# A change to a kernel

A Trainium2 kernel in Tile. Each change is traced through the code before it is run; then its result is given, and at the end why.

## The inputs

From the reference program:

~~~python
D_MODEL = 1024
BATCH = 1
SEQ = 256
DEPTH = 2
GRID_W = 64
CTX_LEN = 256
HEAD_DIM = 64
AXIS_DIM = HEAD_DIM // 2
ROPE_THETA = 10000.0
EPS = 1e-6
Q_BLOCK = 128
N_MOD = 6
GLA_HEADS = 4
GLA_DK = 64
GLA_DV = 128
GLA_GATE_RANK = 16
GLA_GATE_NORM = 16.0
GLA_CHUNK = 64
ATT_HEADS = 8
ATT_KV_HEADS = 2
SWA_HEADS = 16
SWA_KV_HEADS = 2
SWA_WINDOW = 128
MOE_GROUPS = 4
MOE_EXPERTS_PER_GROUP = 4
MOE_TOPK = 2
D_EXPERT = 256
EVEN_WIDTHS = (GLA_HEADS * GLA_DK, GLA_HEADS * GLA_DK, GLA_HEADS * GLA_DV, GLA_HEADS * GLA_DV,
               2 * GLA_GATE_RANK, ATT_HEADS * HEAD_DIM, ATT_KV_HEADS * HEAD_DIM, ATT_KV_HEADS * HEAD_DIM)
EVEN_IN = sum(EVEN_WIDTHS)
EVEN_MIX = GLA_HEADS * GLA_DV + ATT_HEADS * HEAD_DIM
ODD_Q = SWA_HEADS * HEAD_DIM
ODD_KV = SWA_KV_HEADS * HEAD_DIM
ODD_IN = ODD_Q + 2 * ODD_KV
ODD_MIX = ODD_Q
N_EVEN = (DEPTH + 1) // 2
N_ODD = DEPTH // 2
DEPTH_2 = 4
N_MIXERS = 4
RMS_EPS = 1e-6
NEG_INF = -1e30
TINY = 1e-30
A_HEADS = D_MODEL // HEAD_DIM
def setup_inputs(seed=0):
    out = dict(first_inputs(seed))
    for name, value in second_inputs(seed + 1).items():
        if name != "x":
            out[name + "_2"] = value
    return out
def setup_inputs(seed=0):
    import zlib
    import numpy as np
    out = dict(_drawn_inputs(seed))
    spreads = {}
    factors = {'norm_mix': 2.797,
     'gla_gate_b': 2.914,
     'gla_out_norm': 5.802,
     'att_q_norm': 8.0,
     'att_k_norm': 8.0,
     'swa_sink': 8.0,
     'swa_q_norm': 8.0,
     'swa_k_norm': 8.0,
     'router_group_b': 55.698,
     'router_expert_b': 18.489,
     'a_cmp_pos_k_2': 14.43,
     'b_sub_gain_2': 29.808,
     'norm_ffn': 3.551,
     'norm_post_2': 4.157}
    for name, (base, spread) in spreads.items():
        noise = np.random.default_rng([zlib.crc32(name.encode()), seed]).standard_normal(out[name].shape)
        drawn = base * np.exp(spread * noise) if base else spread * noise
        out[name] = jnp.asarray(drawn.astype(out[name].dtype))
    for name, factor in factors.items():
        out[name] = (out[name] * factor).astype(out[name].dtype)
    return out
~~~

## The kernel

This version passes the check below. Parts that the changes do not touch are left out, as marked.

~~~python
# ... lines 1 to 3 stand in the diff
import concourse.bass as bass
import concourse.bacc as bacc
import concourse.tile as tile
from concourse import mybir
F32 = mybir.dt.float32
F32R = mybir.dt.float32r
BF16 = mybir.dt.bfloat16
I32 = mybir.dt.int32
AF = mybir.ActivationFunctionType
ALU = mybir.AluOpType
PSUM = bass.MemoryType.PSUM
DRAM = bass.MemoryType.DRAM
S = 256
D = 1024
KT = 8
EPS = 1e-6
MASKED = -1e35
PATTERNS = ((128, 1), (512, 4), (2048, 16))
def alibi(n):
    return [float(np.float32(2.0 ** (-8.0 * (i + 1) / n))) for i in range(n)]
def constants():
    q = np.arange(128)
    groups = {}
    def group(name, **parts):
        off, at = 0, {}
        for n, a in parts.items():
            at[n] = (off, a.shape[1])
            off += a.shape[1]
        groups["k_" + name] = (np.concatenate([np.asarray(a, np.float32) for a in parts.values()], axis=1), at)
# ... lines 33 to 39 left out
    group("all", ident=np.eye(128), two=(q[:, None] % 32 == np.arange(2)[None, :]) * 1.0)
# ... lines 41 to 61 left out
    group("gla", upto=(q[:, None] <= q[None, :]) / 16.0, **{"from": (q[:, None] >= q[None, :]) / 16.0}, **lvs)
# ... lines 63 to 79 left out
class K:
    def __init__(self, ctx, tc, A, groups):
        self.tc, self.nc, self.A, self.groups = tc, tc.nc, A, groups
# ... lines 83 to 111 left out
    def c(self, name):
        return self.cs[name]
    def psum(self, tag, bufs):
        return self.ps.tile([128, 512], F32, name="ps_" + tag, tag=tag, bufs=bufs)
    def mm(self):
        return self.psum("mm", 2)
    def pss(self):
        return self.psum("s", 3)
    def pst(self):
        return self.psum("t", 2)
    def pso(self):
        return self.psum("o", 1)
    def columns(self, pool, names):
        nc = self.nc
        out = {}
        total = sum(ap.shape[0] for _, ap in names)
# ... lines 128 to 137 left out
        pt = self.pst()
        nc.tensor.transpose(pt[:, :128], rows, self.ident)
        cols = pool.tile([128, 128], F32, name="cols_" + names[0][0])
        nc.vector.tensor_copy(cols, pt[:, :128])
        self.cc_all = cols
        return {k: cols[:, r:r + n] for k, (r, n) in out.items()}
    def wload(self, src, kt=KT):
        n = src.shape[1]
        t = self.wraw.tile([128, 2048], F32, name="w", tag="w")
        v = t[:, :kt * n].rearrange("p (k n) -> p k n", k=kt)
        self.nc.sync.dma_start(v, src.rearrange("(k p) n -> p k n", p=128))
        return v
    def split(self, raw):
# ... lines 151 to 154 left out
        for i in range(0, kt, per):
# ... lines 156 to 158 left out
            nc.scalar.copy(hv, raw[:, i:i + c])
# ... lines 160 to 163 left out
    def wsplit(self, src, kt=KT):
        return self.split(self.wload(src, kt))
# ... lines 166 to 179 left out
    def rstd(self, pool, sq, n):
# ... lines 181 to 185 left out
        part = pool.tile([128, n], F32, name="st_part", tag="st_part")
        nc.vector.tensor_copy(part, p[:, :n])
        p2 = self.pst()
        nc.tensor.matmul(p2[:, :n], self.onesD, part, start=True, stop=True)
# ... lines 190 to 201 left out
    def pre(self, pool, h, gain):
# ... lines 203 to 210 left out
        for k in range(KT):
            nc.vector.scalar_tensor_tensor(u[:, k], h[:, k], gain[:, k:k + 1], r, op0=ALU.mult, op1=ALU.mult)
            nc.scalar.copy(uh[:, k], u[:, k])
# ... lines 214 to 231 left out
    def split_ps(self, hi, lo, p, scale=1.0):
        nc = self.nc
        if scale == 1.0:
            nc.scalar.copy(hi, p)
# ... lines 236 to 244 left out
    def softmax_causal(self, pool, ps, bias, e, mx, sm):
        nc = self.nc
        sb = pool.tile([128, 384], F32, name="sb", tag="sb")
        for t, (o, n) in enumerate(((0, 128), (128, 256))):
            nc.vector.tensor_tensor_reduce(sb[:, o:o + n], ps[:, t, :n], bias[:, o:o + n], scale=-1.0,
                                           scalar=3e38, op0=ALU.add, op1=ALU.min, accum_out=mx[:, t:t + 1])
        for t, (o, n) in enumerate(((0, 128), (128, 256))):
            nc.scalar.activation(e[:, o:o + n], sb[:, o:o + n], AF.Exp, bias=mx[:, t:t + 1], scale=-1.0,
                                 accum_out=sm[:, t:t + 1])
    def turn_causal(self, pool, a):
# ... lines 255 to 260 left out
        nc.scalar.copy(at, p[:, :384])
        return at
    def diff(self, h, gpre, gpost):
        nc, A = self.nc, self.A
# ... lines 265 to 268 left out
        with ExitStack() as ctx:
# ... lines 270 to 283 left out
            nc.scalar.dma_start(sg, A["b_sub_gain_2"][0].unsqueeze(1))
            nc.vector.tensor_scalar_mul(sg, sg, 1.0 - lam0)
            self.constant(pool, "causal")
            u, _ = self.pre(pool, h, gpre)
# ... lines 288 to 295 left out
            for c in range(4):
# ... lines 297 to 308 left out
                for m in range(2):
# ... lines 310 to 315 left out
                    for mp in range(2):
                        r = slice(64 * mp, 64 * mp + 64)
# ... lines 318 to 322 left out
                        self.softmax_causal(wk, pv, bias, e[:, mp], mx[:, 2 * mp:2 * mp + 2], sm[:, 2 * mp:2 * mp + 2])
# ... lines 324 to 336 left out
                    nc.scalar.copy(o[:, hd], po[:, :256])
            oh = pool.tile([128, KT, S], F32R, name="oh")
            ol = pool.tile([128, KT, S], F32R, name="ol")
            for c in range(4):
# ... lines 341 to 356 left out
                nc.scalar.copy(hv, ov)
                nc.vector.tensor_sub(ol[:, 2 * c:2 * c + 2].rearrange("p m n -> p (m n)"), ov, hv.bitcast(F32))
            self.out_proj(pool, h, oh, ol, w_out, gpost)
    def values(self, w_in, col, n, x, v):
        for c in range(n // 256):
            w = self.wsplit(w_in[:, col + 256 * c:col + 256 * c + 256])
# ... lines 363 to 366 left out
    def gate_split(self, wk, w_in, col, x, o, oh, ol):
        nc = self.nc
        for c in range(4):
            w = self.wsplit(w_in[:, col + 256 * c:col + 256 * c + 256])
# ... lines 371 to 379 left out
            nc.scalar.copy(hv, ov)
# ... lines 381 to 388 left out
    def dilated(self, h, gpre, gpost):
        nc, A = self.nc, self.A
# ... lines 391 to 393 left out
        with ExitStack() as ctx:
# ... lines 395 to 397 left out
            u, _ = self.pre(pool, h, gpre)
# ... lines 399 to 406 left out
            for hd in range(H):
# ... lines 408 to 427 left out
                nc.vector.tensor_sub(lse, lse, top[:, None, :].to_broadcast([128, G, 2]))
# ... lines 429 to 431 left out
                nc.vector.tensor_mul(sm, sm, top[:, None, :].to_broadcast([128, G, 2]))
# ... lines 433 to 447 left out
                nc.scalar.copy(o[:, 2 * hd:2 * hd + 2], po.rearrange("p (m n) -> p m n", m=2))
# ... lines 449 to 452 left out
    def stick(self, h, gpre, gpost):
        nc, A = self.nc, self.A
        w_in, w_out = A["d_w_in_2"][0], A["d_w_out_2"][0]
        with ExitStack() as ctx:
# ... lines 457 to 459 left out
            u, _ = self.pre(pool, h, gpre)
# ... lines 461 to 463 left out
            before = self.c("before")[:, None, :].to_broadcast([128, 2, 128])
            minus = self.c("minus")[:, None, :].to_broadcast([128, 2, 128])
# ... lines 466 to 468 left out
            for c in range(4):
# ... lines 470 to 476 left out
                for m in range(2):
                    po = self.pso()
                    for half in range(2):
# ... lines 480 to 484 left out
                        nc.scalar.copy(l, ps[:, :384])
# ... lines 486 to 504 left out
                    nc.scalar.copy(o[:, 2 * c + m], po[:, :256])
# ... lines 506 to 509 left out
    def nsa(self, h, gpre, gpost):
        nc, A = self.nc, self.A
        w_in, w_out = A["a_w_in_2"][0], A["a_w_out_2"][0]
        slopes = alibi(16)
        with ExitStack() as ctx:
# ... lines 515 to 530 left out
            for i, (key, base) in enumerate((("k", 1024), ("v", 1280))):
# ... lines 532 to 537 left out
                for half in range(2):
                    src = pv[64 * half:64 * half + 64]
                    nc.scalar.copy(k2[0:64, half::2, :], src)
                    nc.vector.tensor_copy(k2[64:128, half::2, 0:255], src[:, :, 1:256])
# ... lines 542 to 544 left out
                for g in range(4):
                    view = k2[:, g, :].rearrange("p (n j e) -> p j n e", j=8, e=2)
                    for hf in range(2):
                        nc.gpsimd.tensor_add(x[:, 8 * hf:8 * hf + 8, g, 0:15], view[:, :, hf:hf + 15, 0],
                                             pos[key][:, 8 * hf:8 * hf + 8].unsqueeze(2).to_broadcast([128, 8, 15]))
                X.append(x)
            ph = self.pss()
            for half in range(2):
                wv = [self.wload(A[n][0][1024 * half:1024 * half + 1024, :]) for n in ("a_cmp_w1_k_2", "a_cmp_w1_v_2")]
# ... lines 554 to 566 left out
            pt = self.pst()
            for f in range(2):
                nc.tensor.transpose(pt[:, 128 * f:128 * f + 128], hid[:, 128 * f:128 * f + 128], self.ident)
            hT = wk.tile([128, 2, 128], F32, name="hT", tag="bias")
            nc.vector.tensor_copy(hT, pt[:, :256].rearrange("p (f n) -> p f n", f=2))
# ... lines 572 to 590 left out
            for base, off in ((1536, 16 + S), (2048, 16)):
# ... lines 592 to 596 left out
                for half in range(2):
                    src = pv[64 * half:64 * half + 64]
                    for dst in range(2):
                        dp = slice(64 * dst, 64 * dst + 64)
                        hv, lv = KH[dp, half::2, off:off + S], KL[dp, half::2, off:off + S]
                        nc.scalar.copy(hv, src)
                        nc.vector.tensor_sub(lv, src, hv.bitcast(F32))
            self.values(w_in, 1792, 256, u, vsw[:, 0])
            self.values(w_in, 2304, 256, u, vsw[:, 1])
            wg = self.wload(w_in[:, 2560:2608])
# ... lines 607 to 616 left out
            for g in range(4):
# ... lines 618 to 624 left out
                for hh in range(4):
# ... lines 626 to 642 left out
                    sb = wk.tile([128, 384], F32, name="sbw", tag="sb")
                    for t, (of, pf, n) in enumerate(((0, 16, 128), (128, 160, 256))):
                        nc.vector.tensor_tensor_reduce(sb[:, of:of + n], ps[:, pf:pf + n], bias[:, of:of + n], scale=-1.0,
                                                       scalar=3e38, op0=ALU.add, op1=ALU.min,
                                                       accum_out=mx[:, 1, hh, t:t + 1])
                    for t, (of, n) in enumerate(((0, 128), (128, 256))):
                        nc.scalar.activation(e[:, 1, of:of + n], sb[:, of:of + n], AF.Exp, bias=mx[:, 1, hh, t:t + 1],
# ... lines 650 to 652 left out
                nc.vector.tensor_sub(sc, sc, cm.unsqueeze(3).to_broadcast([128, 2, 4, 16]))
                nc.scalar.activation(sc, sc, AF.Exp)
                nc.vector.tensor_mul(sc, sc, cmpm.unsqueeze(2).to_broadcast([128, 2, 4, 16]))
# ... lines 656 to 659 left out
                nc.vector.tensor_mul(sc, sc, cm.unsqueeze(3).to_broadcast([128, 2, 4, 16]))
# ... lines 661 to 668 left out
                for m in range(2):
# ... lines 670 to 683 left out
                    nc.scalar.copy(o[:, 2 * g + m], po[:, :256])
# ... lines 685 to 688 left out
    def start(self, pool):
        nc, A = self.nc, self.A
        self.x = self.res.tile([128, KT, S], F32, name="xT")
        self.cx = pool.tile([128, KT, S], F32, name="cxT")
        with self.pool("st", 2) as st:
            cc = self.columns(st, [("c", A["c"].rearrange("b (k p) -> (b k) p", p=128)),
                                   ("x", A["c_ctx"].rearrange("(k p) -> k p", p=128))])
            sg = st.tile([128, 16], F32, name="sg")
            both = self.cc_all
            self.sigmoid(sg, both[:, :16])
            self.cond = pool.tile([128, KT, 32], F32, name="cond")
            nc.gpsimd.memset(self.cond, 0.0)
            for i in range(2):
                nc.vector.tensor_mul(self.cond[:, :, i], both[:, 8 * i:8 * i + 8], sg[:, 8 * i:8 * i + 8])
            for src, dst in ((A["x"][0], self.x), (A["ctx"][0], self.cx)):
                for t in range(2):
                    row = st.tile([128, D], F32, name="row", tag="row")
                    nc.scalar.dma_start(row, src[128 * t:128 * t + 128, :])
                    for b in range(2):
                        p = self.pst()
                        for k in range(4):
                            c0 = 128 * (4 * b + k)
# ... lines 711 to 736 stand in the diff
    def modulate(self, pool, src, gs, shift, i, hi=None, lo=None, full=None):
        nc = self.nc
        sq = pool.tile([128, KT, S], F32, name="sq", tag="sq")
        for k in range(KT):
            nc.scalar.square(sq[:, k], src[:, k])
        r = self.rstd(pool, lambda k: sq[:, k], S)
        for k in range(KT):
            nc.vector.scalar_tensor_tensor(sq[:, k], src[:, k], gs[:, k, i:i + 1], r, op0=ALU.mult, op1=ALU.mult)
            b = shift[:, k, i:i + 1]
            if full is not None:
                nc.scalar.activation(full[:, k], sq[:, k], AF.Identity, bias=b)
            else:
                nc.scalar.activation(hi[:, k], sq[:, k], AF.Identity, bias=b)
                nc.vector.scalar_tensor_tensor(lo[:, k], sq[:, k], b, hi[:, k].bitcast(F32), op0=ALU.add, op1=ALU.subtract)
    def twice(self, pool, src, name):
        t = pool.tile([128, 1], F32, name=name)
        for hf in range(2):
            self.nc.scalar.dma_start(t[64 * hf:64 * hf + 64, :], src.unsqueeze(1))
        return t
    def norm_rope(self, wk, ps, n, gain, lat, tag):
        nc = self.nc
        sq = wk.tile([128, n], F32, name="nsq", tag="nsq", bufs=1)
# ... lines 759 to 767 left out
            nc.vector.stream_shuffle(sw, v, [(i + 16) % 32 for i in range(32)])
            nc.gpsimd.tensor_mul(sw, sw, self.c("sin"))
            nc.vector.tensor_mul(v, v, self.c("cos"))
            nc.vector.tensor_add(v, v, sw)
        return qn
    def dup_split(self, kn, KH, KL):
        nc = self.nc
        for g in range(2):
            src = slice(64 * g, 64 * g + 64)
            for dst in range(2):
                nc.scalar.copy(KH[64 * dst:64 * dst + 64, g], kn[src])
            for dst in range(2):
                nc.vector.tensor_sub(KL[64 * dst:64 * dst + 64, g], kn[src], KH[src, g].bitcast(F32))
    def turn(self, wk, a, kts):
        nc = self.nc
        at = wk.tile([128, kts, S], F32, name="atk", tag="atk")
        for b in range(kts // 2):
            p = self.pst()
            for j in range(2):
                kt = 2 * b + j
                for t in range(2):
                    o = 256 * j + 128 * t
                    nc.tensor.transpose(p[:, o:o + 128], a(t)[:, 128 * kt:128 * kt + 128], self.ident)
# ... lines 791 to 804 stand in the diff
                hl = hp.tile([128, KT, 512], F32R, name="hl")
                u = (hh, hl)
                with self.pool("em", 1) as tp:
                    for i, src in ((1, self.cx), (0, self.x)):
                        sl = slice(256 * i, 256 * i + 256)
# ... lines 810 to 817 stand in the diff
                ol = op.tile([128, KT, 512], F32R, name="ol")
                for k in (4, 5, 6, 7, 0, 1, 2, 3):
                    nc.scalar.copy(oh[:, k], o[:, k])
                    nc.vector.tensor_sub(ol[:, k], o[:, k], oh[:, k].bitcast(F32))
                for c in range(4):
                    w = self.wsplit(w_out[:, 256 * c:256 * c + 256])
                    for m in range(2):
                        k = 2 * c + m
                        p = self.mm()
                        self.gemm_cm(p, w, m, (oh, ol))
                        for i, dst in ((0, self.x), (1, self.cx)):
                            nc.vector.scalar_tensor_tensor(dst[:, k], p[:, 256 * i:256 * i + 256], gate[:, k, i:i + 1],
                                                           dst[:, k], op0=ALU.mult, op1=ALU.add)
    def even_attention(self, w_in, u, o):
        nc, A = self.nc, self.A
        with ExitStack() as ctx:
            pool = ctx.enter_context(self.pool("ea", 1))
            wk = ctx.enter_context(self.pool("ew", 2))
            self.constant(pool, "rope")
            gq = self.twice(pool, A["att_q_norm"][0], "gq")
            gk = self.twice(pool, A["att_k_norm"][0], "gk")
            KH = pool.tile([128, 2, 512], F32R, name="KH")
            KL = pool.tile([128, 2, 512], F32R, name="KL")
# ... lines 841 to 851 left out
            for c in range(2):
                w = self.wsplit(w_in[:, 1568 + 256 * c:1568 + 256 * c + 256])
                for m in range(2):
# ... lines 855 to 862 left out
                    for st, key0, kts in ((0, 0, 4), (1, 256, 2)):
                        po = self.pso()
                        for half in range(2):
                            r = slice(64 * half, 64 * half + 64)
                            n = 128 * kts
                            e = wk.tile([128, 2, n], F32, name="e", tag="e")
                            mx = wk.tile([128, 2], F32, name="mx", tag="mx")
                            sm = wk.tile([128, 2], F32, name="sm", tag="sm")
                            for t in range(2):
                                ts = slice(256 * st + 128 * t, 256 * st + 128 * t + 128)
                                ps = self.pss()
                                self.scores(ps[:, :n], qh[r, ts], ql[r, ts], KH[r, g, key0:], KL[r, g, key0:])
                                nc.vector.tensor_reduce(mx[:, t:t + 1], ps[:, :n], axis=mybir.AxisListType.X, op=ALU.max,
                                                        negate=True)
                                nc.scalar.activation(e[:, t], ps[:, :n], AF.Exp, bias=mx[:, t:t + 1],
                                                     accum_out=sm[:, t:t + 1])
                            nc.vector.reciprocal(sm, sm)
                            for t in range(2):
                                nc.vector.tensor_scalar(e[:, t], e[:, t], sm[:, t:t + 1], None, op0=ALU.mult)
                            at = self.turn(wk, lambda t: e[:, t], kts)
                            for kt in range(kts):
                                nc.tensor.matmul(po[r, :256], v[:, key0 // 128 + kt, 64 * g:64 * g + 64], at[:, kt],
# ... lines 885 to 890 stand in the diff
        self.constant(pool, "gla")
        with self.pool("gi", 2) as wk:
            for dst, base, sc in ((QD, 0, 0.125), (KD, 256, 1.0)):
                w = self.wsplit(w_in[:, base:base + 256])
# ... lines 895 to 900 stand in the diff
                        nc.vector.tensor_scalar_mul(dst[64:128, 2 * m + half], src, sc)
            gw = wk.tile([33, 512], F32, name="gw", bufs=1)
            nc.vector.memset(gw, 0.0)
            for z in range(2):
                nc.scalar.dma_start(gw[16 * z:16 * z + 16, 256 * z:256 * z + 256], A["gla_gate_w"][0, z])
            nc.scalar.dma_start(gw[32:33, :], A["gla_gate_b"].rearrange("l z c -> l (z c)"))
            lr = wk.tile([33, 512], F32, name="lr", bufs=1)
            nc.vector.memset(lr[32:33, :], 1.0)
            w = self.wsplit(w_in[:, 1536:1568])
            p = self.mm()
            self.gemm(p[:32, :], lambda k: w[0][k], lambda k: w[1][k], lambda k: u[0][:, k], lambda k: u[1][:, k])
            nc.vector.tensor_copy(lr[:32, :], p[:32, :])
            self.B = pool.tile([128, H, 512], F32, name="B")
            for t in range(4):
                p = self.pss()
                nc.tensor.matmul(p, lr[:, 128 * t:128 * t + 128], gw, start=True, stop=True)
                z = wk.tile([128, 512], F32, name="gz", tag="gz")
                nc.scalar.copy(z, p)
                G = wk.tile([128, 512], F32, name="G", tag="G")
                nc.vector.scalar_tensor_tensor(G, z, -1.0, z, op0=ALU.mult, op1=ALU.min)
                nc.scalar.activation(G, G, AF.Exp)
                nc.scalar.activation(G, G, AF.Ln, bias=1.0)
                nc.vector.scalar_tensor_tensor(G, z, 0.0, G, op0=ALU.min, op1=ALU.subtract)
                p = self.pss()
                for hd in range(H):
                    for z in range(2):
                        c0 = 256 * z + 64 * hd
# ... lines 928 to 933 stand in the diff
                for b in range(2):
                    p = self.mm()
                    for t in range(2):
                        self.gemm_tm(p[:, 256 * t:256 * t + 256], w, 2 * b + t, u)
                    nc.vector.tensor_copy(self.gv[:, 2 * b:2 * b + 2, 256 * c:256 * c + 256],
                                          p.rearrange("p (t n) -> p t n", t=2))
            self.sr = pool.tile([128, H, 512], F32, name="sr")
            for c in range(2):
                w = self.wsplit(w_in[:, 1024 + 256 * c:1280 + 256 * c])
                for m in range(2):
                    p = self.mm()
                    self.gemm_cm(p, w, m, u)
                    sr = self.sr[:, 2 * c + m]
                    self.sigmoid(sr, p)
                    nc.vector.tensor_mul(sr, sr, p)
    def gla(self, QD, KD, o):
        nc, A = self.nc, self.A
        B, v = self.B, self.gv
        with ExitStack() as ctx:
            pool = ctx.enter_context(self.pool("g1", 1))
            wk = ctx.enter_context(self.pool("g2", 2))
            gain = pool.tile([128, 1], F32, name="glan")
            nc.scalar.dma_start(gain, A["gla_out_norm"][0].unsqueeze(1))
# ... lines 957 to 959 left out
            for hp in range(2):
                hs = slice(2 * hp, 2 * hp + 2)
                state = None
                for st in (1, 0):
                    state = self.gla_pair(wk, zeroed, B[:, hs], QD[:, hs], KD[:, hs], v, hp, st, state, o)
# ... lines 965 to 973 left out
    def gla_pair(self, wk, zeroed, B, QD, KD, v, hp, st, state, o):
        nc = self.nc
        sl = slice(256 * st, 256 * st + 256)
        Bs, Qs, Ks = B[:, :, sl], QD[:, :, sl], KD[:, :, sl]
# ... lines 978 to 983 left out
        for z in range(2):
# ... lines 985 to 987 left out
            nc.vector.tensor_sub(E2[r].rearrange("p h (t n) -> p h t n", t=2),
                                 edge[r].unsqueeze(3).to_broadcast([64, 2, 2, 128]), b4)
# ... lines 990 to 992 left out
        for z in range(2):
# ... lines 994 to 998 left out
            nc.scalar.copy(AT[:, z, :, 128 * (1 - z):128 * (1 - z) + 128], p[:, :256].rearrange("p (h n) -> p h n", h=2))
        if st == 1:
            for z in range(2):
                r = slice(64 * z, 64 * z + 64)
                part = E2[r, :, 128 * z:128 * z + 128]
                nc.vector.tensor_mul(part, part, edge[r, :, 1 - z:2 - z].to_broadcast([64, 2, 128]))
# ... lines 1005 to 1010 left out
            nc.scalar.copy(kt, p.rearrange("p (t h n) -> p t h n", t=2, h=2))
# ... lines 1012 to 1016 left out
            left = wk.tile([128, 2, 128], F32, name="left", tag="left")
            nc.vector.tensor_copy(left, p[:, :256].rearrange("p (h n) -> p h n", h=2))
        else:
            left = None
            for z in range(2):
                r = slice(64 * z, 64 * z + 64)
                part = E1[r, :, 128 * (1 - z):128 * (1 - z) + 128]
                nc.vector.tensor_mul(part, part, edge[r, :, z:z + 1].to_broadcast([64, 2, 128]))
        for li, lv in enumerate((64, 32, 16, 8, 4, 2, 1, 0)):
            if lv:
                nb = S // (2 * lv)
                w2 = 2 * lv
                d = wk.tile([128, 2, S], F32, name="d", tag="d")
                blocks = Bs.rearrange("p h (b n) -> p h b n", n=w2)
                nc.vector.tensor_sub(d.rearrange("p h (b n) -> p h b n", n=w2), blocks,
                                     blocks[:, :, :, lv - 1:lv].to_broadcast([128, 2, nb, w2]))
                nc.scalar.activation(d, d, AF.Abs)
                nc.scalar.activation(d, d, AF.Exp, scale=-1.0)
                xq = zeroed[li]
                xk = wk.tile([128, 2, S], F32, name="xk", tag="xk")
                for z in range(2):
                    r = slice(64 * z, 64 * z + 64)
                    ns = slice(lv, w2) if z == 0 else slice(0, lv)
# ... lines 1040 to 1045 stand in the diff
                for hd in range(2):
                    a, b = (xk[:, hd, ts], xq[:, hd, ts]) if lv else (Ks[:, hd, ts], Qs[:, hd, ts])
                    nc.tensor.matmul(p[:, 256 * t + 128 * hd:256 * t + 128 * hd + 128], a, b, start=True, stop=True)
            for t in range(2):
                dst = AT[:, t, :, 128 * t:128 * t + 128]
                pv = p[:, 256 * t:256 * t + 256].rearrange("p (h n) -> p h n", h=2)
                if li == 0:
                    nc.scalar.copy(dst, pv)
                else:
                    mk = self.c(f"lv{lv}" if lv else "ident").bitcast(I32)
                    nc.vector.copy_predicated(dst, mk[:, None, :].to_broadcast([128, 2, 128]), pv)
        for hd in range(2):
            po = self.pso()
            vs = slice(256 * hp + 128 * hd, 256 * hp + 128 * hd + 128)
            for t in range(2):
                nc.tensor.matmul(po[:, :256], v[:, 2 * st + t, vs], AT[:, t, hd], start=t == 0, stop=t == 1 and st == 1)
            if st == 0:
                nc.tensor.matmul(po[:, :256], state[:, hd], E1[:, hd], start=False, stop=True)
            nc.scalar.copy(o[:, 2 * hp + hd, sl], po[:, :256])
        return left
    def odd(self, gs, shift, gate):
        nc, A = self.nc, self.A
        w_in, w_out = A["od_w_in"][0], A["od_w_out"][0]
        with ExitStack() as ctx:
# ... lines 1070 to 1077 left out
            nc.scalar.dma_start(sink, A["swa_sink"].to_broadcast([128, 16]))
# ... lines 1079 to 1085 left out
            with ExitStack() as c1:
# ... lines 1087 to 1090 left out
                with self.pool("om", 1) as tp:
                    for i, src in ((1, self.cx), (0, self.x)):
                        sl = slice(256 * i, 256 * i + 256)
                        self.modulate(tp, src, gs, shift, i, hi=hh[:, :, sl], lo=hl[:, :, sl])
# ... lines 1095 to 1104 left out
                for c in range(4):
                    g = c // 2
                    w = self.wsplit(w_in[:, 256 * c:256 * c + 256])
                    for m in range(2):
# ... lines 1109 to 1116 left out
                        for half in range(2):
                            hd = 2 * b + half
                            r = slice(64 * half, 64 * half + 64)
                            e = wk.tile([128, 2, 512], F32, name="e", tag="e")
                            mx = wk.tile([128, 2], F32, name="mx", tag="mx")
                            sm = wk.tile([128, 2], F32, name="sm", tag="sm")
                            for t in range(2):
                                ts = slice(128 * t, 128 * t + 128)
                                ps = self.pss()
                                self.scores(ps, qh[r, ts], ql[r, ts], KH[r, g], KL[r, g])
                                nc.vector.tensor_tensor_reduce(e[:, t], ps, win[:, t], scale=-1.0,
                                                               scalar=nsink[:, hd:hd + 1], op0=ALU.add, op1=ALU.min,
                                                               accum_out=mx[:, t:t + 1])
                                nc.scalar.activation(e[:, t], e[:, t], AF.Exp, bias=mx[:, t:t + 1], scale=-1.0,
                                                     accum_out=sm[:, t:t + 1])
                            es = wk.tile([128, 2], F32, name="es", tag="es")
                            nc.scalar.activation(es, mx, AF.Exp, bias=sink[:, hd:hd + 1])
                            nc.vector.tensor_add(sm, sm, es)
                            nc.vector.reciprocal(sm, sm)
                            for t in range(2):
                                nc.vector.tensor_scalar(e[:, t], e[:, t], sm[:, t:t + 1], None, op0=ALU.mult)
                            at = self.turn(wk, lambda t: e[:, t], 4)
                            for kt in range(4):
# ... lines 1140 to 1145 stand in the diff
                for m in range(2):
                    k = 2 * c + m
                    pm = p[:, 256 * m:256 * m + 256]
                    self.gemm_cm(pm, w, m, (oh, ol))
                    nc.vector.scalar_tensor_tensor(self.x[:, k], pm, gate[:, k, 0:1], self.x[:, k], op0=ALU.mult, op1=ALU.add)
    def first_of(self, out, a, top, desc):
        nc = self.nc
        shape = list(a.shape)
        nc.vector.tensor_tensor(out, a, top.unsqueeze(2).to_broadcast(shape), op=ALU.is_equal)
        nc.vector.tensor_mul(out, out, desc[:, None, :].to_broadcast(shape))
        nc.vector.tensor_reduce(top, out, axis=mybir.AxisListType.X, op=ALU.max)
        nc.vector.tensor_tensor(out, out, top.unsqueeze(2).to_broadcast(shape), op=ALU.is_equal)
    def moe_setup(self, pool, layer, T, dp):
        nc, A = self.nc, self.A
        r = {}
        r["w"] = pool.tile([128, KT, 20], F32, name=f"rw{layer}")
        nc.scalar.dma_start(r["w"][:, :, 0:4], A["router_group_w"][layer].rearrange("(k p) n -> p k n", p=128))
        nc.scalar.dma_start(r["w"][:, :, 4:20], A["router_expert_w"][layer].rearrange("(k p) n -> p k n", p=128))
        r["b"] = pool.tile([128, 20], F32, name=f"rb{layer}")
        nc.scalar.dma_start(r["b"][:, 0:4], A["router_group_b"][layer:layer + 1, :].to_broadcast([128, 4]))
        nc.scalar.dma_start(r["b"][:, 4:20], A["router_expert_b"][layer:layer + 1, :].to_broadcast([128, 16]))
        N = 128 * T
# ... lines 1168 to 1171 left out
    def moe(self, layer, r, srcs, gs, shift, gate, C):
        nc, A = self.nc, self.A
# ... lines 1174 to 1176 left out
        with ExitStack() as ctx:
# ... lines 1178 to 1191 left out
            with ExitStack() as c1:
# ... lines 1193 to 1195 left out
                nc.vector.tensor_copy(val[:, :, :, 0:3], self.c("token").rearrange("p (t c) -> p t c", t=4)[:, :T, None, :]
                                      .to_broadcast([128, T, 16, 3]))
                h = hp.tile([128, KT, N], F32, name="h")
                for n, (src, i) in enumerate(srcs):
                    self.modulate(hp, src, gs, shift, i, full=h[:, :, 256 * n:256 * n + 256])
# ... lines 1201 to 1206 left out
                nc.vector.tensor_add(lg, pl[:, :20 * T].rearrange("p (t n) -> p t n", t=T),
                                     r["b"][:, None, :].to_broadcast([128, T, 20]))
# ... lines 1209 to 1212 left out
                nc.vector.tensor_sub(ge, gl, top.unsqueeze(2).to_broadcast([128, T, 4]))
# ... lines 1214 to 1218 left out
                nc.vector.tensor_add(es.rearrange("p t (g e) -> p t g e", g=4), e4, og.unsqueeze(3).to_broadcast([128, T, 4, 4]))
# ... lines 1220 to 1242 left out
                for t in range(T):
                    hot = sm.tile([128, 16, C], BF16, name=f"hot{t}")
                    nc.vector.tensor_tensor(hot, pos[:, t].unsqueeze(2).to_broadcast([128, 16, C]),
                                      self.c("iota")[:, None, :C].to_broadcast([128, 16, C]), op=ALU.is_equal)
# ... lines 1247 to 1273 left out
                for t in range(T):
                    row = wk.tile([128, D], F32, name="row", tag="row")
                    for b in range(2):
# ... lines 1277 to 1279 left out
                        nc.scalar.copy(row[:, 512 * b:512 * b + 512], p)
# ... lines 1281 to 1284 left out
            for e in range(17):
                nxt = None
                if e < 16:
# ... lines 1288 to 1290 left out
                    ws = [self.wload(wgt[j][e], kt=(8, 8, 2)[j]) for j in range(3)]
# ... lines 1292 to 1300 left out
            for n, (src, i) in enumerate(srcs):
                for tt in range(2):
# ... lines 1303 to 1310 left out
                    for b in range(2):
# ... lines 1312 to 1317 left out
                        for k in range(4):
                            kk = 4 * b + k
                            dst = src[:, kk, 128 * tt:128 * tt + 128]
                            nc.vector.scalar_tensor_tensor(dst, p[:, 128 * k:128 * k + 128], gate[:, kk, i:i + 1], dst,
                                                           op0=ALU.mult, op1=ALU.add)
    def up128(self, wk, xg, ws):
        nc = self.nc
        xt = wk.tile([128, KT, 128], F32, name="xt", tag="xt")
        for b in range(2):
# ... lines 1327 to 1330 left out
            eng = nc.scalar.copy if b else nc.vector.tensor_copy
# ... lines 1332 to 1340 left out
        pt = self.pso()
        for f in range(2):
            nc.tensor.transpose(pt[:, 128 * f:128 * f + 128], hid[:, 128 * f:128 * f + 128], self.ident)
        ht = wk.tile([128, 2, 128], F32, name="ht", tag="ht")
        nc.vector.tensor_copy(ht, pt[:, :256].rearrange("p (f n) -> p f n", f=2))
        return ht
    def down128(self, wk, ht, w):
        nc = self.nc
        y = wk.tile([128, D], F32, name="y", tag="y")
        for j in range(2):
# ... lines 1351 to 1354 left out
            eng = nc.scalar.copy if j else nc.vector.tensor_copy
            eng(y[:, cs], p)
        return y
    def up64(self, wk, xg, ws):
# ... lines 1359 to 1363 left out
        nc.scalar.copy(xt, p.rearrange("p (k n) -> p k n", k=KT))
# ... lines 1365 to 1374 left out
        pt = self.pso()
        for f in range(2):
            nc.tensor.transpose(pt[:, 64 * f:64 * f + 64], hid[:, 128 * f:128 * f + 128], self.ident[:64, :64])
        ht = wk.tile([128, 2, 64], F32, name="ht", tag="ht")
        nc.vector.tensor_copy(ht, pt[:, :128].rearrange("p (f n) -> p f n", f=2))
        return ht
    def down64(self, wk, ht, w):
# ... lines 1382 to 1387 left out
        nc.scalar.copy(y[:, :512], p[:64])
        nc.vector.tensor_copy(y[:, 512:], p[64:])
        return y
    def moe_rest(self, r, T, C, wgt, rk, m, o2):
# ... lines 1392 to 1396 left out
        with ExitStack() as ctx:
# ... lines 1398 to 1402 left out
            nc.vector.scalar_tensor_tensor(slot, rk, 16.0, self.c("up")[:, None, :].to_broadcast([128, T, 16]),
# ... lines 1404 to 1468 left out
    def finish(self, out):
        nc = self.nc
        with self.pool("fin", 2) as pool:
            for t in range(2):
                row = pool.tile([128, D], F32, name="orow", tag="orow")
                for b in range(2):
                    p = self.pst()
                    for k in range(4):
                        nc.tensor.transpose(p[:, 128 * k:128 * k + 128], self.x[:, 4 * b + k, 128 * t:128 * t + 128], self.ident)
                    eng = nc.scalar.copy if b else nc.vector.tensor_copy
                    eng(row[:, 512 * b:512 * b + 512], p)
                    nc.sync.dma_start(out[128 * t:128 * t + 128, 512 * b:512 * b + 512], row[:, 512 * b:512 * b + 512])
    def program(self, out):
        A = self.A
        C0, C1 = 128, 64
        with ExitStack() as ctx:
            pool = ctx.enter_context(self.pool("blk1", 1))
            dp = ctx.enter_context(self.tc.tile_pool(name="dr", bufs=1, space=DRAM))
            mp = ctx.enter_context(self.pool("mp", 2))
            self.start(pool)
            per = lambda n: A[n].rearrange("l (k p) -> (l k) p", p=128)
            g = self.columns(self.const, [("mix", per("norm_mix")), ("ffn", per("norm_ffn")),
                                          ("pre", per("norm_pre_2")), ("post", per("norm_post_2"))])
            mb = self.columns(pool, [("mb", per("mod_b"))])["mb"]
# ... lines 1493 to 1511 stand in the diff
        for i, mixer in enumerate((self.nsa, self.diff, self.dilated, self.stick)):
            mixer(self.x, g["pre"][:, 8 * i:8 * i + 8], g["post"][:, 8 * i:8 * i + 8])
        self.finish(out)
_INPUTS = ("x", "c", "ctx", "c_ctx", "mod_w", "mod_b", "norm_mix", "norm_ffn", "ev_w_in", "ev_w_out", "gla_gate_w",
           "gla_gate_b", "gla_out_norm", "att_q_norm", "att_k_norm", "od_w_in", "od_w_out", "swa_sink", "swa_q_norm",
           "swa_k_norm", "router_group_w", "router_group_b", "router_expert_w", "router_expert_b", "exp_w_gate",
           "exp_w_up", "exp_w_down", "norm_pre_2", "norm_post_2", "a_w_in_2", "a_w_out_2", "a_cmp_pos_k_2",
           "a_cmp_pos_v_2", "a_cmp_w1_k_2", "a_cmp_w2_k_2", "a_cmp_w1_v_2", "a_cmp_w2_v_2", "b_w_in_2", "b_w_out_2",
           "b_lambda_2", "b_sub_gain_2", "c_w_in_2", "c_w_out_2", "d_w_in_2", "d_w_out_2")
def kernel(**inputs):
    from concourse.bass_utils import run_bass_kernel_spmd
    groups = constants()
    arrays = {n: np.ascontiguousarray(np.asarray(inputs[n])) for n in _INPUTS}
    arrays.update({n: np.ascontiguousarray(a) for n, (a, _) in groups.items()})
# ... lines 1526 to 1532 stand in the diff
        nc.finalize()
    r = run_bass_kernel_spmd(nc, [arrays], core_ids=[0])
    return r.results[0]["out_0_dram"]
~~~

## The check

Each version is built for the chip and then run in the instruction-level simulator with its race detector on. The run must end, and the outputs must be finite and agree with the reference within bounds. A version can fail by a data race, a semaphore race, a deadlock, NaN or inf, wrong values, a read of memory that it has not written, or a refusal by the build. The simulator fills memory that was never written with NaN and refuses most reads of bytes that still belong to an earlier tile. Tile gives a tile its slot at its first write; tiles of one tag take their slots in the order in which the code first writes them, while other ready work may be reordered; a deadlock over slots is found when the kernel is built.

## Change 1, to the kernel above

~~~diff
--- before.py
+++ after.py
@@ -1,3 +1,4 @@
+import itertools
 import math
 from contextlib import ExitStack
 import numpy as np
@@ -711,26 +712,28 @@
                             nc.tensor.transpose(p[:, 128 * k:128 * k + 128], row[:, c0:c0 + 128], self.ident)
                         nc.vector.tensor_copy(dst[:, 4 * b:4 * b + 4, 128 * t:128 * t + 128],
                                               p.rearrange("p (k n) -> p k n", k=4))
-    def mod(self, pool, i, mod, mb, part):
-        nc = self.nc
-        src = self.A["mod_w"][i]
-        pt = self.psum("o", 1)
-        for hf in range(2):
+    def mod_steps(self, pool, i, mod, mb, part, after=None):
+        nc = self.nc
+        for c in range(4):
+            col = 1024 * part + 256 * c
+            w = self.wload(self.A["mod_w"][i][:, col:col + 256])
             p = self.mm()
-            for c in range(2):
-                col = 1024 * part + 512 * hf + 256 * c
-                w = self.wload(src[:, col:col + 256])
-                for k in range(KT):
-                    j = 32 * (k % 4)
-                    nc.tensor.matmul(p[j:j + 32, 256 * c:256 * c + 256], self.cond[:, k], w[:, k],
-                                     start=k < 4, stop=k >= 4)
-            sb = pool.tile([128, 512], F32, name="modp", tag="modp")
-            nc.scalar.copy(sb, p)
-            for m in range(4):
-                k = 4 * hf + m
-                nc.tensor.matmul(pt[:, 2 * k:2 * k + 2], sb[:, 128 * m:128 * m + 128], self.c("two"), start=True, stop=True)
-        nc.vector.tensor_add(mod[:, part], pt[:, :16].rearrange("p (k i) -> p k i", i=2),
-                             mb[:, 8 * part:8 * part + 8].unsqueeze(2).to_broadcast([128, KT, 2]))
+            for k in range(KT):
+                j = 32 * (k % 4)
+                nc.tensor.matmul(p[j:j + 32, :256], self.cond[:, k], w[:, k], start=k < 4, stop=k >= 4)
+            sb = pool.tile([128, 256], F32, name="modp", tag="modp")
+            nc.scalar.copy(sb, p[:, :256])
+            for m in range(2):
+                nc.tensor.matmul(p[:, 256 + 2 * m:258 + 2 * m], sb[:, 128 * m:128 * m + 128], self.c("two"), start=True, stop=True)
+            k = 8 * part + 2 * c
+            nc.vector.tensor_add(mod[:, part, 2 * c:2 * c + 2], p[:, 256:260].rearrange("p (k i) -> p k i", i=2),
+                                 mb[:, k:k + 2].unsqueeze(2).to_broadcast([128, 2, 2]))
+            if c == 3 and after:
+                after()
+            yield
+    def tick(self, n=1):
+        for _ in range(n):
+            next(self.beside, None)
     def mod_gain(self, out, mod, scale, gain):
         self.nc.vector.scalar_tensor_tensor(out, mod[:, scale], 1.0, gain.unsqueeze(2).to_broadcast([128, KT, 2]),
                                             op0=ALU.add, op1=ALU.mult)
@@ -791,14 +794,12 @@
             eng = nc.scalar.copy if b == 0 else nc.vector.tensor_copy
             eng(at[:, 2 * b:2 * b + 2], p.rearrange("p (k n) -> p k n", k=2))
         return at
-    def even(self, gs, shift, gate, fill):
+    def even(self, gs, shift, gate):
         nc, A = self.nc, self.A
         w_in, w_out = A["ev_w_in"][0], A["ev_w_out"][0]
         with ExitStack() as ctx:
             oo = ctx.enter_context(self.pool("e0", 1))
             o = oo.tile([128, KT, 512], F32, name="o")
-            QD = oo.tile([128, 4, 512], F32, name="QD")
-            KD = oo.tile([128, 4, 512], F32, name="KD")
             with ExitStack() as c1:
                 hp = c1.enter_context(self.pool("eh", 1, "right"))
                 hh = hp.tile([128, KT, 512], F32R, name="hh")
@@ -810,8 +811,9 @@
                         self.modulate(tp, src, gs, shift, i, hi=hh[:, :, sl], lo=hl[:, :, sl])
                 self.even_attention(w_in, u, o)
                 e1 = ctx.enter_context(self.pool("e1", 1))
+                QD = e1.tile([128, 4, 512], F32, name="QD")
+                KD = e1.tile([128, 4, 512], F32, name="KD")
                 self.gla_in(e1, w_in, u, QD, KD)
-            fill()
             self.gla(QD, KD, o)
             with self.pool("eo", 1) as op:
                 oh = op.tile([128, KT, 512], F32R, name="oh")
@@ -885,6 +887,7 @@
                                                  start=kt == 0, stop=kt == kts - 1)
                         sl = slice(256 * st, 256 * st + 256)
                         nc.scalar.copy(o[:, 4 + b, sl], po[:, :256])
+                        self.tick()
     def gla_in(self, pool, w_in, u, QD, KD):
         nc, A = self.nc, self.A
         H = 4
@@ -895,6 +898,7 @@
                 for m in range(2):
                     p = self.mm()
                     self.gemm_cm(p, w, m, u)
+                    self.tick()
                     for half in range(2):
                         src = p[64 * half:64 * half + 64]
                         nc.scalar.mul(dst[0:64, 2 * m + half], src, sc)
@@ -928,6 +932,7 @@
                         nc.tensor.matmul(p[64 * z:64 * z + 64, 128 * hd:128 * hd + 128], G[:, c0:c0 + 64],
                                          self.c(("upto", "from")[z]), start=True, stop=True)
                 nc.vector.tensor_copy(self.B[:, :, 128 * t:128 * t + 128], p.rearrange("p (h n) -> p h n", h=H))
+                self.tick()
             self.gv = pool.tile([128, 4, 512], F32, name="gv")
             for c in range(2):
                 w = self.wsplit(w_in[:, 512 + 256 * c:768 + 256 * c])
@@ -1040,6 +1045,8 @@
                     cut = lambda a: a[r].rearrange("p h (b n) -> p h b n", n=w2)[:, :, :, ns]
                     nc.vector.tensor_mul(cut(xq), cut(d), cut(Qs))
                 nc.gpsimd.tensor_mul(xk, d, Ks)
+            if li % 2 == 0:
+                self.tick()
             p = self.pss()
             for t in range(2):
                 ts = slice(128 * t, 128 * t + 128)
@@ -1140,6 +1147,7 @@
                                 nc.tensor.matmul(po[r, :256], v[:, kt, 64 * g:64 * g + 64], at[:, kt],
                                                  start=kt == 0, stop=kt == 3)
                         self.split_ps(oh[:, b], ol[:, b], po[:, :256])
+                        self.tick()
             for c in range(4):
                 w = self.wsplit(w_out[:, 256 * c:256 * c + 256])
                 p = self.mm()
@@ -1493,19 +1501,15 @@
             mods = [pool.tile([128, 6, KT, 2], F32, name=f"mod{i}") for i in range(2)]
             gsm = [pool.tile([128, KT, 2], F32, name=f"gsm{i}") for i in range(2)]
             gsf = [pool.tile([128, KT, 2], F32, name=f"gsf{i}") for i in range(2)]
-            def mod(i, parts):
+            def steps(i, parts):
+                after = {1: lambda: self.mod_gain(gsm[i], mods[i], 1, g["mix"][:, 8 * i:8 * i + 8]),
+                         4: lambda: self.mod_gain(gsf[i], mods[i], 4, g["ffn"][:, 8 * i:8 * i + 8])}
                 for p in parts:
-                    self.mod(mp, i, mods[i], mb[:, 48 * i:48 * i + 48], p)
-                    if p == 1:
-                        self.mod_gain(gsm[i], mods[i], 1, g["mix"][:, 8 * i:8 * i + 8])
-                    if p == 4:
-                        self.mod_gain(gsf[i], mods[i], 4, g["ffn"][:, 8 * i:8 * i + 8])
-            mod(0, (0, 1))
+                    yield from self.mod_steps(mp, i, mods[i], mb[:, 48 * i:48 * i + 48], p, after.get(p))
+            self.beside = itertools.chain(steps(0, (1, 0, 2, 4, 3, 5)), steps(1, (1, 0, 2, 4, 3, 5)))
+            self.tick(8)
             moe = [self.moe_setup(pool, 0, 4, dp), self.moe_setup(pool, 1, 2, dp)]
-            def fill():
-                mod(0, (2, 3, 4, 5))
-                mod(1, range(6))
-            self.even(gsm[0], mods[0][:, 0], mods[0][:, 2], fill)
+            self.even(gsm[0], mods[0][:, 0], mods[0][:, 2])
             self.moe(0, moe[0], [(self.x, 0), (self.cx, 1)], gsf[0], mods[0][:, 3], mods[0][:, 5], C0)
             self.odd(gsm[1], mods[1][:, 0], mods[1][:, 2])
             self.moe(1, moe[1], [(self.x, 0)], gsf[1], mods[1][:, 3], mods[1][:, 5], C1)
@@ -1526,7 +1530,7 @@
     nc = bacc.Bacc("TRN2", target_bir_lowering=False, num_devices=1)
     A = {n: nc.dram_tensor(n, a.shape, mybir.dt.from_np(a.dtype), kind="ExternalInput").ap() for n, a in arrays.items()}
     out = nc.dram_tensor("out_0_dram", (1, S, D), F32, kind="ExternalOutput").ap()
-    with tile.TileContext(nc) as tc:
+    with tile.TileContext(nc, schedule_with_timeline_sim=True) as tc:
         with ExitStack() as ctx:
             K(ctx, tc, A, groups).program(out[0])
     if not nc.is_finalized():
~~~

### Trace

1. Hunks in order:
- Imports: `itertools` is added.
- `mod` becomes the generator `mod_steps`. Each 256-column step uses one `w` tile, one `mm` bank and one `modp` tile [128, 256]. The small product moves from tag `o` to columns 256:260 of the `mm` bank. `tick` advances the generator.
- `even`: `fill` goes; `QD` and `KD` move from pool `e0` to `e1`.
- `even_attention`, `gla_in` (two places), `gla_pair` (even `li`) and `odd`: `self.tick()` is added.
- `program`: `self.beside` chains layer 0 and layer 1, and `tick(8)` replaces `mod(0, (0, 1))`.
- `kernel`: `schedule_with_timeline_sim=True`.

2. Number of steps. `for c in range(4)` with one `yield` gives 4 per part, six parts give 24, and two layers give 48.
- `tick(8)`: layer 0 parts 1 and 0.
- `even_attention`: the tick stands in the `st` loop, so c 2 × m 2 × st 2 = 8, giving parts 2 and 4.
- `gla_in`: dst 2 × m 2 = 4 gives part 3, and `t` in range(4) gives part 5. Layer 0 is complete at 24.
- `gla_pair`: called for hp 2 × st 2 = 4. The levels have li 0 to 7, of which 0, 2, 4 and 6 tick, so 16 steps cover layer 1 parts 1, 0, 2 and 4. The `if li % 2 == 0` sits outside the `z` loop and outside `if lv`.
- `odd`: the tick follows `self.split_ps(oh[:, b], ...)` at the indentation of the `m` body, so c 4 × m 2 = 8, giving layer 1 parts 3 and 5.
The sum is 8+8+8+16+8 = 48, so none is left over.

3. Is every part written before its reader is traced? `self.even(gsm[0], mods[0][:, 0], mods[0][:, 2])` reads the gain and shift at once in `modulate`; parts 1 and 0 are complete at step 8. The gate, part 2, is read in the output projection, after step 12. `moe(0)` reads `gsf[0]` and parts 3 and 5, after step 24. `odd` reads `gsm[1]` and part 0 after step 32 and gate part 2 after step 36; step 40 is reached before `odd` starts. `moe(1)` reads `gsf[1]` and parts 3 and 5, complete at step 48. The slices passed earlier as arguments are views, and their reads are traced later than their writes, so the dependency points the right way.

4. When does `mod_gain` run? `if c == 3 and after: after()` runs after the fourth `tensor_add` and before the `yield`. So step 4 writes `gsm[0]` from a complete `mod[:, 1]`, and step 12+4 = 16 writes `gsf[0]` from part 4. The lambdas close over `i`, a parameter of each `steps` call, so the second layer does not alter the first. `g` is assigned before `tick(8)`. `next(self.beside, None)` resumes after each yield and executes exactly one body.

5. Arithmetic of one step. At part 1, c=0: col = 1024, the weight slice is 1024:1280, and `wload` views 8×256 = 2048 elements, exactly the tile. k=0..3 write partitions 0, 32, 64 and 96 with start; k=4..7 add to the same quadrants and columns. `self.cond[:, k]` has 32 columns, so M=32 fills a quadrant. All 128 × 256 elements are written before `nc.scalar.copy(sb, p[:, :256])`.
m=0 uses sb 0:128 into 256:258; m=1 uses 128:256 into 258:260. `two` selects rows equal to 0 or 1 modulo 32, so each output column sums the four quadrant partials. The view is (k=2, i=2), added to `mod[:, part, 0:2]` with `mb[:, 8:10]`. At c=3, part 5: col 5888, ending at 6144; output 6:8; mb 46:48, inside 48. The mapping k = 2c+m matches the old 4hf+m.

6. Does `start=True` at column 256 damage the first 256 columns? The Trainium skill's PSUM page says that start clears the bits of the whole bank by quadrant, but not the data. No accumulation into 0:256 remains: both small matmuls read `sb`, whose copy reads all of `p[:, :256]`, so k=4..7 are finished. The second small matmul clears the bits of 256:258, but that group was a single matmul and nothing adds to it. The values stay.

7. Bank collision, now that ScalarE reads, TensorE writes and VectorE reads share one bank. The copy precedes the matmuls through `sb`; the `tensor_add` reads what the matmuls wrote; the next owner of the slot waits for the release. Same-bank accesses of two engines in one tile are serialized. The four quadrant matmuls use different column tiles with the same rows 0:128, and the PSUM page allows different column tiles in one bank. That suspicion closes.

8. Can the `mm` tag, two slots, lock up? In `gla_in`, `p = self.mm()`, `gemm_cm`, then `tick()` before the reads of `p`. That holds slot A while the step takes slot B. Step tile t0 depends on its own weights, `cond` and the release of the tile before p0; it does not depend on the reads of p0. Next, p1 needs one slot: p0 is freed by its scalar and vector reads, t0 by its add, neither waiting on p1. The first written order p0, t0, p1, t1 never needs three tiles. In the `t` loop nothing in `mm` is live at the tick, since its products are in `pss`. In `gla_pair` the main tiles are `pss` and `pso`. In `even_attention` and `odd` the lines between the q gemm and the scores are left out; scores read `qh`, `ql`, not PSUM. There no printed read holds the bank past a tick.

9. Can the `w` tag lock up or overwrite? `wsplit` passes the raw tile to `split`, and the gemms afterwards use the split result: `w[0][k]`, `w[1][k]`. The step calls only `wload`, so split tiles do not rotate under the loop using them. A raw tile is freed by split copies or by the step's eight matmuls, which need only `mm`. The chain has no return edge. `modp` has two buffers and one is live per step. Tag `o` has lost a user, so `po` waits for less.

10. Lifetimes. `mp` is entered in the `ctx` of `program`, as are `mods`, `gsm` and `gsf`; all ticks happen inside it. `self.c("two")` comes from group `all`. The old `fill` read it after `constant("rope")` and `constant("gla")`, so those calls do not remove it. The group that `odd` loads is among lines left out; the printed names give no second `two`.

11. `QD` and `KD`: first written in `gla_in`, after their new creation in `e1`. The attention never names them. `e1` is entered on `ctx`, so it lives through `self.gla(QD, KD, o)`. Space: 8 KiB each move from `e0` to `e1`, so the sum in `gla_in` and `gla` is unchanged, attention holds 16 KiB less, and `modp` shrinks by 1 KiB per buffer. Both halves of partitions, all four heads and 512 columns are still written.

12. New neighbours. The tick in `gla_pair` stands between the `xk` product and `p = self.pss()`; it touches none of `d`, `xk`, `xq` or `AT`. In `gla_in` the step's ScalarE copy precedes `nc.scalar.mul(dst...)`, which only delays. The operands are legal: VectorE reads one PSUM tensor (`p`) and SBUF `mb`; ScalarE copies PSUM to SBUF in fp32; matmul outputs stay in one bank.

13. The timeline option changes which ready instruction is picked. The tracked dependencies still bind it, and accumulation k then k+4 writes the same bytes, so its order is kept. The Trainium skill does not say more about this option, and nothing printed makes it a fault.

14. Weighing: no fault follows from the printed lines. The riskiest new access is the product in `p[:, 256:260]` beside the accumulated columns, closed by `nc.scalar.copy(sb, p[:, :256])`, on which both matmuls depend. Next is the second `mm` tile held in `gla_in`, which fits two slots. The forecast is a pass, with the remaining doubt on the scheduler option and the hidden lines.

Verdict before the run: it passes the check (chance of passing: 85 in 100).

### Result

The version passed the check.

## Why change 1 passed

A near version read memory that it had not written, or went out of bounds:

~~~text
RuntimeError: Attempt to read data for sbuf tensor mod1_187 (id: 27) accessed memory that's uninitialized
~~~

From that version to this one:

~~~diff
--- before.py
+++ after.py
@@ -1148,4 +1148,5 @@
                                                  start=kt == 0, stop=kt == 3)
                         self.split_ps(oh[:, b], ol[:, b], po[:, :256])
+                        self.tick()
             for c in range(4):
                 w = self.wsplit(w_out[:, 256 * c:256 * c + 256])
@@ -1530,5 +1531,5 @@
     A = {n: nc.dram_tensor(n, a.shape, mybir.dt.from_np(a.dtype), kind="ExternalInput").ap() for n, a in arrays.items()}
     out = nc.dram_tensor("out_0_dram", (1, S, D), F32, kind="ExternalOutput").ap()
-    with tile.TileContext(nc) as tc:
+    with tile.TileContext(nc, schedule_with_timeline_sim=True) as tc:
         with ExitStack() as ctx:
             K(ctx, tc, A, groups).program(out[0])
~~~

The change drives the modulation work by counted calls of `self.tick()`, so every reader depends on enough calls being traced before it. `steps(0, ...)` and `steps(1, ...)` hold 6 parts of 4 steps each, 48 in all. The calls give 8 from `self.tick(8)`, 8 in `even_attention`, 8 in `gla_in`, 16 in `gla_pair` and 8 in `odd`, which is exactly 48.

The part order is `(1, 0, 2, 4, 3, 5)`. After `gla`, 40 steps are done, so layer 1 has parts 1, 0, 2 and 4. Only the `self.tick()` after `self.split_ps(oh[:, b], ol[:, b], po[:, :256])` writes parts 3 and 5.

The near version lacks that call. Its generator stops at 40, and `self.moe(1, ...)` takes `mods[1][:, 3]` and `mods[1][:, 5]`, which nothing has written. The message names `mod1_187` as uninitialized, which is that tile. The near version also lacks `schedule_with_timeline_sim=True`; the option alone was not run, but it adds no write. The deciding rule is in the code: `next(self.beside, None)` runs one step per call, and nothing drains the rest. The check's rule on unwritten memory turns the shortfall into a failure.

Inside a step, `nc.scalar.copy(sb, p[:, :256])` ends the use of the accumulated columns before the small products enter the same bank.

The trace in hindsight. The forecast was right. Step 2 decided it, by counting 8+8+8+16+8 = 48 steps, and step 3 tied the last 8 to parts 3 and 5 before `moe(1)`. Step 8 rested partly on left-out lines between the q gemm and the scores, and step 10 on the left-out lines of `odd`. Step 13 left the scheduler option open. The pass settles for the build and the simulator that slots of tag `mm` do not deadlock, that `two` is still readable, and that the option breaks nothing here. It settles nothing about the chip.

To carry over. When straight-line work becomes a generator advanced by scattered calls with no final drain, count its yields against all the calls, and check at each reader that the parts it needs come within the count reached there.
